# A change to a kernel

A Trainium2 kernel in raw Bass. Each change is traced through the code before it is run; then its result is given, and at the end why.

## The inputs

From the reference program:

~~~python
D_MODEL = 1024
BATCH = 1
SEQ = 256
DEPTH = 1
N_HEADS = 16
N_KV_GROUPS = 4
HEADS_PER_GROUP = N_HEADS // N_KV_GROUPS
D_QK = 96
D_V = 64
CMP_BLOCK = 32
CMP_STRIDE = 16
CMP_HIDDEN = 256
SLC_BLOCK = 64
SLC_TOPN = 16
SLC_QUERY_BLOCK = 64
WINDOW = 512
WIN_QUERY_BLOCK = 128
ATTN_SCALE = D_QK ** -0.5
FORCE_BONUS = 1e6
N_BUCKETS = 32
MAX_DISTANCE = 128
CONV_CHANNELS = D_MODEL
CONV_WIDTH = 31
PEER_HEADS = 8
PEER_NKEYS = 128
PEER_EXPERTS = PEER_NKEYS * PEER_NKEYS
PEER_DQ = 256
PEER_TOPK = 16
PEER_TOKEN_BLOCK = 128
Q_COLS = N_HEADS * D_QK
K_COLS = N_KV_GROUPS * D_QK
V_COLS = N_KV_GROUPS * D_V
NSA_GATE_COLS = 3 * N_HEADS
GLU_COLS = 2 * CONV_CHANNELS
MERGE_COLS = 2 * D_MODEL
IN_SPLITS = (Q_COLS, K_COLS, K_COLS, K_COLS, V_COLS, V_COLS, V_COLS, NSA_GATE_COLS, GLU_COLS, MERGE_COLS)
IN_COLS = sum(IN_SPLITS)
NORM_EPS = 1e-6
NEG_INF = -1e30
kernel_name = 'hybrid_nsa_conformer_peer_block'
~~~

The reference program's inputs, by name, type and shape:

~~~text
x: float32 [1, 256, 1024]
c: float32 [1, 1024]
w_ada: float32 [1, 1024, 6144]
b_ada: float32 [1, 6144]
g_pre_mix: float32 [1, 1024]
g_post_mix: float32 [1, 1024]
g_pre_ffn: float32 [1, 1024]
g_post_ffn: float32 [1, 1024]
rel_table: float32 [32, 16]
w_in: float32 [1, 1024, 7600]
cmp_w1k: float32 [1, 3072, 256]
cmp_w2k: float32 [1, 256, 96]
cmp_pos_k: float32 [1, 32, 96]
cmp_w1v: float32 [1, 2048, 256]
cmp_w2v: float32 [1, 256, 64]
cmp_pos_v: float32 [1, 32, 64]
w_attn_out: float32 [1, 1024, 1024]
conv_w: float32 [1, 31, 1, 1024]
conv_b: float32 [1, 1024]
conv_ln_g: float32 [1, 1024]
conv_ln_b: float32 [1, 1024]
w_conv_out: float32 [1, 1024, 1024]
w_out: float32 [1, 1024, 1024]
peer_wq: float32 [1, 1024, 2048]
peer_subkeys: float32 [1, 8, 2, 128, 128]
peer_u: float32 [1, 16384, 1024]
peer_v: float32 [1, 16384, 1024]
~~~

## The kernel

This version passes the check below. Parts that the changes do not touch are left out, as marked.

~~~python
from contextlib import ExitStack
import numpy as np
# ... lines 3 to 8 stand in the diff
ACT = mybir.ActivationFunctionType
AX = mybir.AxisListType.X
P = 128
D = 1024
DT = D // P
SEQ = 256
TT = SEQ // P
HEADS = 16
GROUPS = 4
REP = HEADS // GROUPS
DQK = 96
DV = 64
CMP_L = 32
CMP_ST = 16
NCMP = SEQ // CMP_ST - 1
HID = 256
SCALE = DQK ** -0.5
BUCKETS = 32
MAXDIST = 128
TAPS = 31
PADT = TAPS - 1
PH = 8
NK = 128
TOPK = 16
NE = PH * TOPK
REV = 2 * SEQ - 1
# ... lines 35 to 47 stand in the diff
    def add(self, ins):
        ins.then_inc(self.sem, 1)
        self.k += 1
        return self.n + self.k
    def link(self, ins):
        self.eng.wait_ge(self.sem, self.add(ins))
    def enter(self, i, per):
        self.base, self.per = self.n + self.k, per
        self.n, self.k = self.base + i * per, 0
    def leave(self, times):
        assert self.k == self.per, self.k
        self.n, self.k = self.base + self.per * times, 0
def build(nc, a, out):
    ctx = ExitStack()
    with ctx:
        def sb(name, shape, dt=F32):
            return ctx.enter_context(nc.sbuf_tensor(name, shape, dt))
        def sem(name):
            return ctx.enter_context(nc.semaphore(name))
        arena = sb("arena", [P, 16, D])
        ring = arena[:, 0:RING, :]
        front = arena[:, 4:8, :].rearrange("p a b -> p (a b)")
# ... lines 70 to 82 stand in the diff
        subk = kT_[:, 0:2 * PH * NK].rearrange("p (m k) -> p m k", k=NK)
        V = sb("V", [P, TT, 2 * GROUPS * DV])
        gates = sb("gates", [P, TT, 3, HEADS])
        upad = upad_.rearrange("p (j t) -> p j t", j=DT)
        y = sb("y", [P, DT, SEQ])
        yf = y[:, :, :].rearrange("p a b -> p (a b)")
        swork = yf[:, 0:512].rearrange("p (m k) -> p m k", k=NK)
        cand = yf[:, 512:1024].rearrange("p (h c) -> p h c", h=2)
        cwork = yf[:, 1024:1536].rearrange("p (h c) -> p h c", h=2)
# ... lines 92 to 101 stand in the diff
        cact = sc[:, 3072:4096]
# ... lines 103 to 109 stand in the diff
        revsb = S_[0:HEADS, 0:512]
        wide = S_[:, :].rearrange("p (j t) -> p j t", j=DT)
        junk = S_[:, :]
        PT = sb("PT", [P, 2, 512])
        tmp = PT[:, :, :].rearrange("p a b -> p (a b)")
        PcT = sb("PcT", [P, 512])
        cols = sb("cols", [P, NCOLS])
        mod = sb("mod", [P, 48])
        modst = sb("modst", [P, 8])
        A1 = sb("A1", [P, DT])
# ... lines 120 to 144 left out
        rstd = sb("rstd", [P, 8])
# ... lines 146 to 164 left out
        pb = ctx.enter_context(nc.psum_tensor("pb", [P, 8, 512], F32))
        s_x, s_c, s_cols, s_tbl, s_oh, s_small = (sem(n) for n in
                                                  ("x_in", "c_in", "cols_in", "table_in", "onehot_in", "small_in"))
        ring_in = [sem(f"ring_in{i}") for i in range(RING)]
        ada_in1 = [sem(f"ada_in1_{i}") for i in range(8)]
        ada_in = [sem(f"ada_in{i}") for i in range(8)]
# ... lines 171 to 176 stand in the diff
            sem(n) for n in ("a_evac", "a_v", "a_hk", "a_kc", "a_hv", "a_vc", "a_stdc", "a_z"))
        a_cexp, a_exp, a_pt, a_pct, a_at, a_row, a_h2T, a_q, a_wexp = (
            sem(n) for n in ("a_cexp", "a_exp", "a_pt", "a_pct", "a_at", "a_row", "a_h2T", "a_q", "a_wexp"))
        a_s = sem("a_s")
        a_turn, a_gl, a_dg = sem("a_turn"), sem("a_gl"), sem("a_dg")
        p_rev, p_cmpb, p_xT, p_mean, p_var, p_hk, p_kc, p_hv, p_vc = (
            sem(n) for n in ("p_rev", "p_cmpb", "p_xT", "p_mean", "p_var", "p_hk", "p_kc",
                             "p_hv", "p_vc"))
        p_cs, p_s, p_t, p_ct, p_o, p_at, p_ao, p_row, p_out, p_h2T, p_q, p_sc = (
            sem(n) for n in ("p_cs", "p_s", "p_t", "p_ct", "p_o", "p_at", "p_ao", "p_row", "p_out", "p_h2T",
                             "p_q", "p_sc"))
        v_chain, v_xs, v_hT, v_y, v_vec, v_pos, v_yc, v_sq, v_yn, v_zb = (
            sem(n) for n in ("v_chain", "v_xs", "v_hT", "v_y", "v_vec", "v_pos", "v_yc", "v_sq", "v_yn", "v_zb"))
        v_cs, v_csub, v_st, v_mx, v_coef, v_o, v_at, v_m, v_row, v_x2, v_h2 = (
            sem(n) for n in ("v_cs", "v_csub", "v_st", "v_mx", "v_coef", "v_o", "v_at", "v_m", "v_row", "v_x2",
                             "v_h2"))
        v_idx, v_wsub, v_cf, v_out = sem("v_idx"), sem("v_wsub"), sem("v_cf"), sem("v_out")
        u_in = [sem(f"u_in{i}") for i in range(CH)]
        v_in = [sem(f"v_in{i}") for i in range(CH)]
        u_free, v_free, g_staged, g_turn = sem("u_free"), sem("v_free"), sem("g_staged"), sem("g_turn")
        o_done = sem("o_done")
        rev_dram = nc.dram_tensor("rev_scratch", (HEADS, P, REV), F32).ap()
        def unit_keys(n):
            tt, h = divmod(n, HEADS)
            return tt, h, h // REP, h % REP, P * (tt + 1)
        NU = TT * HEADS
        block = ctx.enter_context(nc.Block())
        @block.sync
# ... lines 205 to 218 stand in the diff
            sp.dma_start(posk[:, :], a["pos_k"]).then_inc(s_small, 16)
# ... lines 220 to 226 stand in the diff
            for t in range(TT):
                sp.wait_ge(v_out, t + 1)
                sp.dma_start(out[t * P:(t + 1) * P, :], x[:, t, :]).then_inc(o_done, 16)
            sp.wait_ge(o_done, 16 * TT)
        @block.gpsimd
        def _(g):
# ... lines 233 to 235 left out
            nc.gpsimd.memset(ones[:, :], 1.0 / D).then_inc(g_const, 1)
            g_ch.link(nc.gpsimd.memset(ident[:, :], 0.0))
            nc.gpsimd.affine_select(out=ident[:, :], in_=ident[:, :], compare_op=ALU.not_equal, fill=1.0, base=0,
                                    pattern=[[-1, P]], channel_multiplier=1).then_inc(g_const, 1)
            nc.gpsimd.iota(iota16[:, :], pattern=[[1, TOPK]], base=0, channel_multiplier=0,
                           allow_small_or_imprecise_dtypes=True).then_inc(g_const, 1)
# ... lines 242 to 265 stand in the diff
                g.sem_inc(g_turn, 1)
                for b in range(SEG):
                    c = k * SEG + b
                    nc.gpsimd.tensor_copy(stage[:, b, :], idx[:, c, :]).then_inc(g_staged, 1)
                    g.wait_ge(g_staged, c + 1)
                    g.sem_inc(g_turn, 1)
                    for s in range(CH):
                        g.wait_ge(u_free, c * CH + (s + 1))
                        g.sem_inc(g_turn, 1)
# ... lines 275 to 278 left out
                    for s in range(CH):
                        g.wait_ge(v_free, c * CH + (s + 1))
                        g.sem_inc(g_turn, 1)
# ... lines 282 to 286 left out
        def _(pe):
            mm = nc.tensor.matmul
            pe.sem_inc(v_free, CH // 2)
            pe.wait_ge(g_const, 4)
            pe.wait_ge(v_xs, TT)
            for j in range(DT):
                for t in range(TT):
                    o = (j % 2) * SEQ + t * P
# ... lines 295 to 317 stand in the diff
            for t in range(TT):
                for n in range(NCMP):
# ... lines 320 to 334 stand in the diff
                last = mm(pb[:, 4, 0:SEQ], ones[:, :], y[:, k, :], start=(k == 0), stop=(k == DT - 1))
            last.then_inc(p_mean, 1)
            def hidden(bank, dk, A, B):
                for hh in range(2):
                    for l in range(CMP_L):
                        src, o = (A, l) if l < CMP_ST else (B, l)
# ... lines 341 to 347 left out
            hidden(5, DQK, kcA, kcB).then_inc(p_hk, 1)
# ... lines 349 to 359 left out
            hidden(7, DV, vcA, vcB).then_inc(p_hv, 1)
            pe.wait_ge(a_hv, 1)
            for g in range(GROUPS):
                for k in range(2):
# ... lines 364 to 376 stand in the diff
            pe.wait_ge(a_stdc, 1)
            def cmp_scores(gi):
                tt, g = divmod(gi, GROUPS)
# ... lines 380 to 392 left out
            def scores(n):
                tt, h, g, hh, keys = unit_keys(n)
                if n >= 2:
                    pe.wait_ge(v_st, n - 1)
# ... lines 397 to 409 left out
            def values(n):
# ... lines 411 to 417 left out
                bank = 6 + hh // 2
# ... lines 419 to 438 left out
            pe.wait_ge(v_at, 2 * GROUPS * TT)
            pe.wait_ge(a_pt, NU)
            pe.wait_ge(a_pct, GROUPS * TT)
            for t in range(TT):
                for jj in range(2):
                    for j in range(4):
                        last = nc.tensor.transpose(pb[:, 2 + 2 * t + jj, j * P:(j + 1) * P],
# ... lines 446 to 459 stand in the diff
                for j in range(DT):
# ... lines 461 to 474 stand in the diff
                for t in range(TT):
                    o = (j % 2) * SEQ + t * P
# ... lines 477 to 496 stand in the diff
            pe.sem_inc(v_free, CH // 2)
            def expert_chunk(t, b, c, first=False):
                for s in range(CH):
# ... lines 500 to 512 left out
        def _(act):
            fn = nc.scalar.activation
            def turn():
                act.sem_inc(a_turn, 1)
            act.wait_ge(s_c, 16)
            fn(cact, cact, ACT.Silu).then_inc(a_c, 1)
            act.wait_ge(s_x, 16)
            for t in range(TT):
                fn(xs[:, t, :], x[:, t, :], ACT.Square, accum_out=ss[:, t:t + 1]).then_inc(a_ss, 1)
            act.wait_ge(a_ss, TT)
            act.wait_ge(g_const, 4)
            fn(std[:, 0:TT], ss[:, 0:TT], ACT.Sqrt, scale=1.0 / D, bias=eps[:, :]).then_inc(a_std, 1)
            def evac(tile, s, dst, func, rows_=P):
# ... lines 526 to 538 stand in the diff
            for t in range(TT):
                o = t * NCMP * HEADS
# ... lines 541 to 560 stand in the diff
            act.wait_ge(p_kc, 1)
            fn(kcT[:, :], pb[0:DQK, 6, 0:GROUPS * NCMP], ACT.Copy).then_inc(a_kc, 1)
            act.wait_ge(p_var, 1)
            fn(stdc[:, :], pb[:, 4, SEQ:2 * SEQ], ACT.Sqrt, bias=eps[:, :]).then_inc(a_stdc, 1)
            act.wait_ge(v_yn, 1)
# ... lines 566 to 576 stand in the diff
                act.wait_ge(v_mx, n + 1)
                if gi >= 2 and hh == 0:
                    act.wait_ge(v_coef, gi - 1)
                for b in range(2):
                    fn(S[:, n % 2, b, 0:keys], S[:, n % 2, b, 0:keys], ACT.Exp, bias=nm[:, n % 2, b:b + 1],
                       accum_out=Z[:, gi % 2, hh, 1 + b:2 + b]).then_inc(a_exp, 1)
            for n in range(NU + 1):
                gi = n // REP
                if n < NU:
                    if n % REP == 0:
                        act.wait_ge(v_csub, gi + 1)
                        fn(Sc[:, :, :], Sc[:, :, :], ACT.Exp).then_inc(a_cexp, 1)
                    exps(n)
                if n >= 1:
# ... lines 591 to 595 left out
                    fn(PT[:, u % 2, 0:2 * P * (tt + 1)], pb[:, 2 + u % 2, 0:2 * P * (tt + 1)],
                       ACT.Copy).then_inc(a_pt, 1)
                if n < NU and n % REP == 1:
                    act.wait_ge(p_ct, gi + 1)
                    if gi >= 1:
                        act.wait_ge(p_o, gi * REP)
                    fn(PcT[0:NCMP, :], pb[0:NCMP, 5, :], ACT.Copy).then_inc(a_pct, 1)
# ... lines 603 to 621 stand in the diff
                act.wait_ge(a_ss, 2 * TT + t + 1)
# ... lines 623 to 634 stand in the diff
                       ACT.Copy).then_inc(a_s, 1)
            def unit_exp(k):
                act.wait_ge(v_wsub, k + 1)
                fn(wgt[:, SEG * k:SEG * (k + 1), :], wgt[:, SEG * k:SEG * (k + 1), :], ACT.Exp).then_inc(a_wexp, 1)
            unit_exp(0)
            for k in range(UNITS):
                if k + 1 < UNITS:
                    unit_exp(k + 1)
                with act.Fori(0, SEG // 2) as i:
                    for b in range(2):
                        c = i * 2 + (SEG * k + b)
                        act.wait_ge(u_free, c * CH + 2 * CH)
                        fn(gl[:, b, :], dot[:, b, :], ACT.Gelu_apprx_tanh).then_inc(a_gl, 1)
                        act.wait_ge(v_cf, c + 1)
                        for s in range(CH):
                            fn(diag[:, b, s, :], ident[:, :], ACT.Copy, scale=cf[:, b, s:s + 1]).then_inc(a_dg, 1)
            for t in range(TT):
# ... lines 652 to 655 left out
                fn(std[:, 6 + t:7 + t], ss[:, 6 + t:7 + t], ACT.Sqrt, scale=1.0 / D, bias=eps[:, :]).then_inc(a_std, 1)
        @block.vector
        def _(dve):
            V_ = nc.vector
            ch = Chain(dve, v_chain)
            dve.sem_inc(u_free, CH)
            def ada_part(i, landed, n, w=adaw):
                for s in range(8):
                    dve.wait_ge(landed[s], n * 16 + 16)
                    V_.tensor_tensor_reduce(out=w[:, s, :], in0=w[:, s, :], in1=cact, scale=1.0, scalar=0.0,
                                            op0=ALU.mult, op1=ALU.add, accum_out=modst[:, s:s + 1]
                                            ).then_inc(ada_used, 1)
                dve.wait_ge(ada_used, i * 8 + 8)
# ... lines 669 to 690 stand in the diff
                    last = V_.tensor_tensor(u, u, y[:, r * 4 + jj, :], ALU.mult)
                    n = ch.add(last)
                dve.wait_ge(v_chain, n)
                for k in range(TAPS):
                    for jj in range(4):
# ... lines 696 to 700 left out
                        else:
                            dve.wait_ge(v_chain, n - 3 + (jj if k == TAPS - 1 else 0))
                            ins = V_.scalar_tensor_tensor(out=y[:, j, :], in0=upad[:, j, k:k + SEQ], scalar=w,
                                                          in1=y[:, j, :], op0=ALU.mult, op1=ALU.add)
                        if k < TAPS - 1:
                            n = ch.add(ins)
# ... lines 707 to 717 stand in the diff
            ch.add(V_.tensor_copy(vec4[:, 2, :], mod[:, 24:32]))
            ch.link(V_.tensor_tensor(vec4[:, 3, :], mod[:, 40:48], cols[:, C_GOF:C_GOF + DT], ALU.mult))
            dve.wait_ge(a_evac, T_V)
            dve.wait_ge(s_small, 64)
            dve.wait_ge(v_hT, DT)
            for dst, src, pos, dk, o in ((kcA, kT[0:DQK, :, 0, :], posk, DQK, 0), (kcB, kT[0:DQK, :, 0, :], posk, DQK, CMP_ST),
                                         (vcA, vcT[0:DV, :, :], posv, DV, 0), (vcB, vcT[0:DV, :, :], posv, DV, CMP_ST)):
                V_.tensor_tensor(
# ... lines 726 to 728 left out
                    ALU.add).then_inc(v_pos, 1)
            dve.wait_ge(p_mean, 1)
            ch.link(V_.tensor_tensor(y[:, :, :], y[:, :, :],
                                     pb[:, 4, 0:SEQ].unsqueeze(1).broadcast_to((P, DT, SEQ)), ALU.subtract))
            V_.tensor_tensor(upad[:, :, 0:SEQ], y[:, :, :], y[:, :, :], ALU.mult).then_inc(v_sq, 1)
            dve.wait_ge(a_stdc, 1)
            ch.link(V_.reciprocal(stdc[:, :], stdc[:, :]))
# ... lines 736 to 742 stand in the diff
                dve.wait_ge(ring_used, T_CO + j + 1)
                V_.tensor_tensor(upad[:, j, 0:SEQ], pb[:, j % 4, 0:SEQ], sig[:, DT + j, :], ALU.mult).then_inc(v_zb, 1)
            dve.wait_ge(tb_in, 16)
            dve.wait_ge(a_cmpb, 1)
            dve.wait_ge(p_vc, 1)
            def cmp_logits(gi):
# ... lines 749 to 752 left out
                V_.scalar_tensor_tensor(out=Sc[:, :, :],
                                        in0=pb[:, 4, 0:REP * NCMP].rearrange("p (h n) -> p h n", h=REP),
                                        scalar=SCALE, in1=tbc[:, tt, g * REP:(g + 1) * REP, :],
                                        op0=ALU.mult, op1=ALU.add).then_inc(v_cs, 1)
                dve.wait_ge(v_cs, gi + 1)
                ch.link(V_.tensor_reduce(nmc[:, :], Sc[:, :, :], AX, ALU.max))
                V_.tensor_tensor(Sc[:, :, :], Sc[:, :, :], nmc[:, :].unsqueeze(2).broadcast_to((P, REP, NCMP)),
                                 ALU.subtract).then_inc(v_csub, 1)
# ... lines 761 to 772 left out
            def combine(gi):
# ... lines 774 to 786 left out
                for pr in range(2):
                    dve.wait_ge(v_o, 2 * gi + pr + 1)
                    o = (g * REP + 2 * pr) * DV
                    V_.tensor_reduce(attn[:, tt, o:o + 2 * DV].rearrange("p (h d) -> p h d", d=DV),
                                     otmp[:, pr, :].rearrange("p (h b d) -> p h d b", h=2, b=3),
                                     AX, ALU.add).then_inc(v_at, 1)
# ... lines 793 to 804 left out
            wide_bank = (0, 1, 6, 7)
            def row(v):
                if v:
                    dve.wait_ge(p_row, v)
# ... lines 809 to 814 stand in the diff
                dve.wait_ge(ring_used, T_AO + j + 1)
# ... lines 816 to 839 stand in the diff
                dve.wait_ge(v_chain, n)
                for m in range(n_rows):
                    ch.add(V_.max_index(idxs(m)[:, 0:8], vals(m)[:, 0:8], src(m)))
                    n = ch.add(V_.match_replace(work(m), vals(m)[:, 0:8], src(m), -3.0e38))
# ... lines 844 to 892 left out
            for k in range(UNITS):
# ... lines 894 to 897 left out
                with dve.Fori(0, SEG // 2) as i:
                    for b in range(2):
                        c = i * 2 + (SEG * k + b)
                        for s in range(CH):
                            dve.wait_ge(u_in[s], c * 16 + 16)
                            V_.tensor_tensor_reduce(out=urow[:, s, :], in0=urow[:, s, :], in1=h2[:, t, :], scale=1.0,
                                                    scalar=0.0, op0=ALU.mult, op1=ALU.add,
                                                    accum_out=dot[:, b, s:s + 1]).then_inc(u_free, 1)
                        dve.wait_ge(a_gl, c + 1)
                        V_.tensor_tensor(cf[:, b, :], gl[:, b, :], wgt[:, c, :], ALU.mult).then_inc(v_cf, 1)
            for t in range(TT):
# ... lines 909 to 915 stand in the diff
def bucket(dist):
    exact = BUCKETS // 2
    nf = np.maximum(dist, 1).astype(np.float32)
    big = exact + (np.log(nf / np.float32(exact)) / np.float32(np.log(MAXDIST / exact)) * np.float32(BUCKETS - exact)).astype(np.int32)
    b = np.where(dist < exact, dist, np.minimum(big, BUCKETS - 1))
# ... lines 921 to 981 left out
~~~

## The check

Each version is built for the chip and then run in the instruction-level simulator with its race detector on. The run must end, and the outputs must be finite and agree with the reference within bounds. A version can fail by a data race, a semaphore race, a deadlock, NaN or inf, wrong values, a read of memory that it has not written, or a refusal by the build. The simulator fills memory that was never written with NaN and refuses most reads of bytes that still belong to an earlier tile.

## Change 1, to the kernel above

~~~diff
--- before.py
+++ after.py
@@ -3,6 +3,7 @@
 import concourse.bass as bass
 from concourse import mybir
 F32 = mybir.dt.float32
+F32R = mybir.dt.float32r
 I32 = mybir.dt.int32
 U32 = mybir.dt.uint32
 ALU = mybir.AluOpType
@@ -35,13 +36,17 @@
 EPS = 1e-6
 NEG = -1e30
 RING = 4
+SPLITS = 2
+ROUND = 8
 CH = 8
 CPT = NE // CH
 SEG = 4
 UNITS = TT * CPT // SEG
 T_GLU, T_MERGE, T_GROUP, T_V, T_CO, T_AO, T_OUT, T_WQ, TILES = 0, 16, 32, 64, 72, 80, 88, 96, 112
+T_PLAIN = T_WQ + 4
 C_BADA, C_GPM, C_GOM, C_GPF, C_GOF, C_CB, C_LG, C_LB, C_CW = 0, 48, 56, 64, 72, 80, 88, 96, 104
 NCOLS = C_CW + TAPS * DT
+VHALF = (2 * GROUPS * DV + 3 * HEADS) // 2
 class Chain:
     def __init__(self, eng, sem):
         self.eng, self.sem, self.n, self.k = eng, sem, 0, 0
@@ -70,13 +75,16 @@
         upad_ = front[:, 0:DT * (PADT + SEQ)]
         vcT = front[:, DT * (PADT + SEQ):DT * (PADT + SEQ) + GROUPS * SEQ].rearrange("p (g t) -> p g t", g=GROUPS)
         adaw = arena[:, 8:16, :]
-        adaw1 = arena[:, 0:8, :]
+        adaw0 = arena[:, 0:8, :]
         w1 = arena[:, 8:16, :].rearrange("p a b -> p (a b)").rearrange("p (l n) -> p l n", n=HID)
         urow = arena[:, 8:16, :]
         def vrow(s):
             return arena[:, (s + 4) % CH, :]
         x = sb("x", [P, TT, D])
-        hT = sb("hT", [P, DT, SEQ])
+        whi = sb("whi", [P, SPLITS, D], F32R)
+        wlo = sb("wlo", [P, SPLITS, D], F32R)
+        xhi = sb("xhi", [P, DT, SEQ], F32R)
+        xlo = sb("xlo", [P, DT, SEQ], F32R)
         qT = sb("qT", [P, HEADS, SEQ])
         kT_ = sb("kT", [P, GROUPS * 3 * SEQ])
         kT = kT_[:, :].rearrange("p (g b t) -> p g b t", g=GROUPS, b=3)
@@ -92,10 +100,12 @@
         oneh = yf[:, 1536:2048].rearrange("p (e c) -> p e c", c=TOPK)
         sig = sb("sig", [P, 2 * DT, SEQ])
         h2 = sig[:, 0:8, :].rearrange("p a b -> p (a b)").rearrange("p (t d) -> p t d", t=TT)
-        tb = sb("tb", [P, HEADS, SEQ])
-        tbf = tb[:, :, :].rearrange("p a b -> p (a b)")
-        ohc = tbf[0:BUCKETS + 1, 0:NCMP * SEQ].rearrange("p (n t) -> p n t", n=NCMP)
-        rows = tbf.rearrange("p (v d) -> p v d", v=4)
+        tb = arena[:, 8:12, :].rearrange("p a b -> p (a b)").rearrange("p (h t) -> p h t", h=HEADS)
+        qf = qT[:, :, :].rearrange("p a b -> p (a b)")
+        ohc = qf[0:BUCKETS + 1, 0:NCMP * SEQ].rearrange("p (n t) -> p n t", n=NCMP)
+        rows = [qf[:, v * D:(v + 1) * D] for v in range(3)] + [V[:, :, :].rearrange("p a b -> p (a b)")]
+        query = qT[:, 0:4, :]
+        h2T = qT[:, 4:12, :]
         sc = sb("sc", [P, 4096])
         xs = sc[:, 0:2048].rearrange("p (t d) -> p t d", t=TT)
         ohr = sc[0:BUCKETS + 1, 2048:2560]
@@ -103,7 +113,6 @@
         kcA, kcB, vcA, vcB = (sc[:, 1024 * i:1024 * i + 1024].rearrange("p (g t) -> p g t", g=GROUPS)
                               for i in range(4))
         attn = xs
-        attnT = sc[:, 2048:4096].rearrange("p (j t) -> p j t", j=DT)
         ssb = sc[:, :].rearrange("p (t m k) -> p t m k", t=TT, k=NK)
         S_ = sb("S", [P, 2 * 2 * SEQ])
         S = S_[:, :].rearrange("p (u b t) -> p u b t", u=2, b=2)
@@ -171,6 +180,7 @@
         ada_more = [sem(f"ada_more{i}") for i in range(8)]
         rev_out, tb_in, w1_in, sub_in = sem("rev_out"), sem("tb_in"), sem("w1_in"), sem("sub_in")
         ring_used, ada_used = sem("ring_used"), sem("ada_used")
+        w_hi, w_lo, x_hi, x_lo = sem("w_hi"), sem("w_lo"), sem("x_hi"), sem("x_lo")
         g_const, g_rowok, g_chain = sem("g_const"), sem("g_rowok"), sem("g_chain")
         a_c, a_ss, a_std, a_rev, a_cmpb = (sem(n) for n in ("a_c", "a_ss", "a_std", "a_rev", "a_cmpb"))
         a_evac, a_v, a_hk, a_kc, a_hv, a_vc, a_stdc, a_z = (
@@ -205,14 +215,14 @@
         def _(sp):
             sp.dma_start(cact, a["c"].partition_broadcast(P)).then_inc(s_c, 16)
             for s in range(8):
-                sp.dma_start(adaw[:, s, :], a["w_ada"][s]).then_inc(ada_in[s], 16)
+                sp.dma_start(adaw0[:, s, :], a["w_ada"][s]).then_inc(ada_in[s], 16)
             sp.dma_start(cols[:, :], a["cols"]).then_inc(s_cols, 16)
             sp.dma_start(x[:, :, :], a["x"].rearrange("(t p) d -> p t d", p=P)).then_inc(s_x, 16)
             for s in range(8):
-                sp.dma_start(adaw1[:, s, :], a["w_ada"][8 + s]).then_inc(ada_in1[s], 16)
+                sp.dma_start(adaw[:, s, :], a["w_ada"][8 + s]).then_inc(ada_in1[s], 16)
             sp.dma_start(table[0:BUCKETS, :], a["rel_table"]).then_inc(s_tbl, 16)
             for s in range(RING):
-                sp.wait_ge(ada_used, 8 + s + 1)
+                sp.wait_ge(ada_used, s + 1)
                 sp.dma_start(ring[:, s, :], a["w_stream"][s]).then_inc(ring_in[s], 16)
             sp.dma_start(ohr, a["onehot_rev"]).then_inc(s_oh, 16)
             sp.dma_start(ohc, a["onehot_cmp"]).then_inc(s_oh, 16)
@@ -220,7 +230,11 @@
             sp.dma_start(posv[:, :], a["pos_v"]).then_inc(s_small, 16)
             sp.dma_start(w2k[:, :, :], a["w2k"]).then_inc(s_small, 16)
             sp.dma_start(w2v[:, :, :], a["w2v"]).then_inc(s_small, 16)
-            with sp.Fori(1, TILES // RING) as r:
+            with sp.Fori(1, T_PLAIN // RING + 1) as r:
+                for s in range(RING):
+                    sp.wait_ge(w_lo, (r - 1) * RING + s + 1)
+                    sp.dma_start(ring[:, s, :], a["w_stream"][r * RING + s]).then_inc(ring_in[s], 16)
+            with sp.Fori(T_PLAIN // RING + 1, TILES // RING) as r:
                 for s in range(RING):
                     sp.wait_ge(ring_used, (r - 1) * RING + s + 1)
                     sp.dma_start(ring[:, s, :], a["w_stream"][r * RING + s]).then_inc(ring_in[s], 16)
@@ -242,24 +256,59 @@
             g_ch.link(nc.gpsimd.memset(rowok[:, :], 1.0))
             nc.gpsimd.affine_select(out=rowok[:, :], in_=rowok[:, :], compare_op=ALU.is_ge, fill=0.0,
                                     base=-(CMP_L - 1), pattern=[[0, 1]], channel_multiplier=1).then_inc(g_rowok, 1)
+            def split_lo(slot, tile):
+                g.wait_ge(w_hi, tile + 1)
+                g.sem_inc(g_turn, 1)
+                nc.gpsimd.tensor_tensor(wlo[:, slot % SPLITS, :], ring[:, slot % RING, :],
+                                        whi[:, slot % SPLITS, :].bitcast(F32), ALU.subtract).then_inc(w_lo, 1)
+            def ada_load(i):
+                for s in range(8):
+                    g.wait_ge(ada_used, (i - 1) * 8 + s + 1)
+                    g.dma_start(adaw[:, s, :], a["w_ada"][i * 8 + s]).then_inc(ada_more[s], 16)
+            def split_rounds(first, last):
+                with g.Fori(first, last) as r:
+                    for s in range(ROUND):
+                        split_lo(s, r * ROUND + s)
+            for s in range(2):
+                split_lo(s, s)
+            ada_load(2)
+            for s in range(2, ROUND):
+                split_lo(s, s)
+            for s in range(2):
+                split_lo(s, ROUND + s)
+            ada_load(3)
+            for s in range(2, ROUND):
+                split_lo(s, ROUND + s)
+            split_rounds(2, 4)
+            ada_load(4)
             g.wait_ge(a_rev, 1)
             g.dma_start(rev_dram, revsb[:, 0:REV].unsqueeze(1).broadcast_to((HEADS, P, REV))).then_inc(rev_out, 16)
-            g.wait_ge(rev_out, 16)
-            g.wait_ge(p_cmpb, 1)
-            g.dma_start(tb[:, :, :], bass.AP(rev_dram.tensor, P - 1, [[REV - 1, P], [P * REV, HEADS], [1, SEQ]])
-                        ).then_inc(tb_in, 16)
-            with g.Fori(2, 6) as i:
-                for s in range(8):
-                    g.wait_ge(ada_used, (i - 1) * 8 + s + 1)
-                    g.sem_inc(g_turn, 1)
-                    g.dma_start(adaw[:, s, :], a["w_ada"][i * 8 + s]).then_inc(ada_more[s], 16)
+            split_rounds(4, 7)
+            ada_load(5)
+            split_rounds(7, 8)
             g.wait_ge(ada_used, 48)
             g.dma_start(w1[0:DQK, :, :], a["w1k"]).then_inc(w1_in, 16)
+            split_rounds(T_V // ROUND, T_CO // ROUND)
+            for s in range(SPLITS):
+                split_lo(s, T_CO + s)
             g.wait_ge(p_hk, 1)
             g.dma_start(w1[0:DV, :, :], a["w1v"]).then_inc(w1_in, 16)
+            g.wait_ge(rev_out, 16)
+            g.wait_ge(p_hv, 1)
+            g.dma_start(tb, bass.AP(rev_dram.tensor, P - 1, [[REV - 1, P], [P * REV, HEADS], [1, SEQ]])
+                        ).then_inc(tb_in, 16)
+            for s in range(SPLITS, ROUND):
+                split_lo(s, T_CO + s)
+            for s in range(SPLITS):
+                split_lo(s, T_AO + s)
             g.wait_ge(p_s, NU)
             g.dma_start(subk, a["subkeys"]).then_inc(sub_in, 16)
-            g.wait_ge(p_hv, 1)
+            for s in range(SPLITS, ROUND):
+                split_lo(s, T_AO + s)
+            split_rounds(T_OUT // ROUND, T_WQ // ROUND)
+            for s in range(T_PLAIN - T_WQ):
+                split_lo(s, T_WQ + s)
+            g.wait_ge(v_st, NU)
             g.wait_ge(v_m, DT)
             with g.Fori(0, UNITS) as k:
                 g.wait_ge(v_idx, k + 1)
@@ -295,23 +344,26 @@
                     last = nc.tensor.transpose(pb[:, 4 + j // 2, o:o + P], xs[:, t, j * P:(j + 1) * P], ident[:, :])
                 if j % 2:
                     last.then_inc(p_xT, 1)
-            def landed(tile):
-                pe.wait_ge(ring_in[tile % RING], 16 * (tile // RING + 1))
-            def column_tile(bank, slot, src):
+            def column_tile(bank, slot, tile):
+                w = slot % SPLITS
+                pe.wait_ge(w_hi, tile + 1)
                 for k in range(DT):
-                    last = mm(pb[:, bank, 0:SEQ], ring[:, slot, k * P:(k + 1) * P], src[:, k, :],
-                              start=(k == 0), stop=(k == DT - 1))
+                    mm(pb[:, bank, 0:SEQ], whi[:, w, k * P:(k + 1) * P], xhi[:, k, :], start=(k == 0), stop=False)
+                for k in range(DT):
+                    mm(pb[:, bank, 0:SEQ], whi[:, w, k * P:(k + 1) * P], xlo[:, k, :], start=False, stop=False)
+                pe.wait_ge(w_lo, tile + 1)
+                for k in range(DT):
+                    last = mm(pb[:, bank, 0:SEQ], wlo[:, w, k * P:(k + 1) * P], xhi[:, k, :],
+                              start=False, stop=(k == DT - 1))
                 last.then_inc(ring_used, 1)
             def column_round(r, first=False):
-                for s in range(RING):
-                    pe.wait_ge(ring_in[s], r * 16 + 16)
-                    if not first:
-                        pe.wait_ge(a_evac, (r - 1) * RING + (s + 1))
-                    column_tile(s, s, hT)
-            pe.wait_ge(v_hT, DT)
+                for s in range(ROUND):
+                    if not first or s >= 4:
+                        pe.wait_ge(a_evac, r * ROUND + (s - 3))
+                    column_tile(s % 4, s, r * ROUND + s)
+            pe.wait_ge(x_lo, DT)
             column_round(0, first=True)
-            with pe.Fori(1, T_MERGE // RING) as r:
-                column_round(r)
+            column_round(1)
             pe.wait_ge(s_tbl, 16)
             pe.wait_ge(s_oh, 32)
             mm(pb[0:HEADS, 4, :], table[:, :], ohr, start=True, stop=True).then_inc(p_rev, 1)
@@ -320,15 +372,18 @@
                     o = (t * NCMP + n) * HEADS
                     last = mm(pb[:, 5, o:o + HEADS], ohc[:, n, t * P:(t + 1) * P], table[:, :], start=True, stop=True)
             last.then_inc(p_cmpb, 1)
-            with pe.Fori(T_MERGE // RING, T_V // RING) as r:
+            with pe.Fori(T_MERGE // ROUND, T_V // ROUND) as r:
                 column_round(r)
             pe.wait_ge(a_evac, T_V)
             for k in range(DT):
-                landed(T_V + k)
+                w = k % SPLITS
+                pe.wait_ge(w_lo, T_V + k + 1)
                 for t in range(TT):
-                    h = hT[:, k, t * P:(t + 1) * P]
-                    mm(pb[:, t, :], h, ring[:, k % RING, 0:512], start=(k == 0), stop=(k == DT - 1))
-                    last = mm(pb[:, 2 + t, 0:48], h, ring[:, k % RING, 512:560], start=(k == 0), stop=(k == DT - 1))
+                    for hf in range(2):
+                        cols_ = slice(hf * VHALF, (hf + 1) * VHALF)
+                        for xp, wp in ((xhi, whi), (xlo, whi), (xhi, wlo)):
+                            last = mm(pb[:, 2 * t + hf, 0:VHALF], xp[:, k, t * P:(t + 1) * P], wp[:, w, cols_],
+                                      start=(k == 0 and xp is xhi and wp is whi), stop=(k == DT - 1 and wp is wlo))
                 last.then_inc(ring_used, 1)
             pe.wait_ge(v_y, 2)
             for k in range(DT):
@@ -364,13 +419,12 @@
                     last = mm(pb[0:NCMP, 5, g * DV:(g + 1) * DV], hidv[:, k, g * NCMP:(g + 1) * NCMP], w2v[:, k, :],
                               start=(k == 0), stop=(k == 1))
             last.then_inc(p_vc, 1)
-            pe.wait_ge(a_z, DT)
-            pe.wait_ge(a_v, 4)
-            for j in range(DT):
-                landed(T_CO + j)
+            pe.wait_ge(x_lo, 2 * DT)
+            pe.wait_ge(a_v, 6)
+            for j in range(DT):
                 if j >= 4:
                     pe.wait_ge(v_zb, j - 3)
-                column_tile(j % 4, j % RING, y)
+                column_tile(j % 4, j, T_CO + j)
             pe.wait_ge(a_kc, 1)
             pe.wait_ge(a_vc, 1)
             pe.wait_ge(v_zb, DT)
@@ -446,14 +500,13 @@
                                                    attn[:, t, (4 * jj + j) * P:(4 * jj + j + 1) * P], ident[:, :])
                     last.then_inc(p_at, 1)
             wide_bank = (0, 1, 6, 7)
-            pe.wait_ge(a_at, 4)
+            pe.wait_ge(x_lo, 2 * DT + 4)
             pe.wait_ge(v_o, 2 * GROUPS * TT)
             for j in range(DT):
-                landed(T_AO + j)
                 if j >= 4:
                     pe.wait_ge(v_m, j - 3)
-                column_tile(wide_bank[j % 4], j % RING, attnT)
-            for v in range(4):
+                column_tile(wide_bank[j % 4], j, T_AO + j)
+            def row(v):
                 pe.wait_ge(v_row, v + 1)
                 if v >= 2:
                     pe.wait_ge(a_row, v - 1)
@@ -461,14 +514,21 @@
                     last = mm(pb[:, 2 + 2 * (v % 2) + j // 4, (j % 4) * P:(j % 4 + 1) * P], wide[:, j, :], ident[:, :],
                               start=True, stop=True)
                 last.then_inc(p_row, 1)
-            pe.wait_ge(v_m, DT)
+            for v in range(2):
+                row(v)
             for k in range(DT):
-                landed(T_OUT + k)
+                w = k % SPLITS
+                pe.wait_ge(x_lo, 2 * DT + 4 + k + 1)
+                pe.wait_ge(w_lo, T_OUT + k + 1)
                 for t in range(TT):
                     for hf in range(2):
-                        last = mm(pb[:, 6 * t + hf, :], y[:, k, t * P:(t + 1) * P],
-                                  ring[:, k % RING, hf * 512:(hf + 1) * 512], start=(k == 0), stop=(k == DT - 1))
+                        cols_ = slice(hf * 512, (hf + 1) * 512)
+                        for xp, wp in ((xhi, whi), (xlo, whi), (xhi, wlo)):
+                            last = mm(pb[:, 6 * t + hf, :], xp[:, k, t * P:(t + 1) * P], wp[:, w, cols_],
+                                      start=(k == 0 and xp is xhi and wp is whi), stop=(k == DT - 1 and wp is wlo))
                 last.then_inc(ring_used, 1)
+            for v in range(2, 4):
+                row(v)
             pe.wait_ge(v_h2, TT)
             pe.wait_ge(a_row, 4)
             for j in range(DT):
@@ -477,20 +537,28 @@
                     last = nc.tensor.transpose(pb[:, 2 + j // 2, o:o + P], h2[:, t, j * P:(j + 1) * P], ident[:, :])
                 if j % 2:
                     last.then_inc(p_h2T, 1)
-            pe.wait_ge(a_h2T, 4)
+            pe.wait_ge(x_lo, 3 * DT + 8)
             pe.wait_ge(sub_in, 16)
             for m in range(2 * PH + 1):
                 if m < 2 * PH:
-                    landed(T_WQ + m)
                     if m >= 2:
                         pe.wait_ge(a_q, m - 1)
-                    column_tile(m % 2, m % RING, hT)
+                    if T_WQ + m < T_PLAIN:
+                        column_tile(m % 2, m, T_WQ + m)
+                    else:
+                        pe.wait_ge(ring_in[m % RING], 16 * ((T_WQ + m) // RING + 1))
+                        if T_WQ + m == T_PLAIN:
+                            pe.wait_ge(a_h2T, 4)
+                        for k in range(DT):
+                            last = mm(pb[:, m % 2, 0:SEQ], ring[:, m % RING, k * P:(k + 1) * P], h2T[:, k, :],
+                                      start=(k == 0), stop=(k == DT - 1))
+                        last.then_inc(ring_used, 1)
                 if m >= 1:
                     pe.wait_ge(a_q, m)
                     if m >= 3:
                         pe.wait_ge(a_s, m - 2)
                     for t in range(TT):
-                        last = mm(pb[:, 2 + (m - 1) % 2, t * NK:(t + 1) * NK], qT[:, m - 1, t * P:(t + 1) * P],
+                        last = mm(pb[:, 2 + (m - 1) % 2, t * NK:(t + 1) * NK], query[:, (m - 1) % 4, t * P:(t + 1) * P],
                                   subk[:, m - 1, :], start=True, stop=True)
                     last.then_inc(p_sc, 1)
             pe.wait_ge(ring_used, TILES)
@@ -526,13 +594,26 @@
                 act.wait_ge(ring_used, tile + (s + 1))
                 turn()
                 fn(dst, pb[0:rows_, s % 4, 0:SEQ], func).then_inc(a_evac, 1)
-            act.wait_ge(v_hT, DT)
-            with act.Fori(0, T_MERGE // RING) as r:
-                for s in range(RING):
+            def split_hi(slot, tile):
+                act.wait_ge(ring_in[slot % RING], tile_landed(slot, tile))
+                if not isinstance(tile, int) or tile >= SPLITS:
+                    act.wait_ge(ring_used, tile + (1 - SPLITS))
+                turn()
+                fn(whi[:, slot % SPLITS, :], ring[:, slot % RING, :], ACT.Copy).then_inc(w_hi, 1)
+            def tile_landed(slot, tile):
+                return (tile - slot % RING) * (16 // RING) + 16
+            split_hi(0, 0)
+            split_hi(1, 1)
+            for j in range(DT):
+                act.wait_ge(v_hT, j + 1)
+                fn(xhi[:, j, :], y[:, j, :], ACT.Copy).then_inc(x_hi, 1)
+            with act.Fori(0, T_MERGE // ROUND) as r:
+                for s in range(ROUND):
+                    split_hi(s + SPLITS, r * ROUND + (s + SPLITS))
                     if s % 2 == 0:
-                        evac(r * RING, s, upad[:, r * 2 + s // 2, PADT:PADT + SEQ], ACT.Copy)
+                        evac(r * ROUND, s, upad[:, r * 4 + s // 2, PADT:PADT + SEQ], ACT.Copy)
                     else:
-                        evac(r * RING, s, y[:, r * 2 + s // 2, :], ACT.Sigmoid)
+                        evac(r * ROUND, s, y[:, r * 4 + s // 2, :], ACT.Sigmoid)
             act.wait_ge(p_rev, 1)
             fn(revsb, pb[0:HEADS, 4, :], ACT.Copy).then_inc(a_rev, 1)
             act.wait_ge(p_cmpb, 1)
@@ -541,20 +622,27 @@
                 last = fn(tbc[:, t, :, :],
                           pb[:, 5, o:o + NCMP * HEADS].rearrange("p (n h) -> p h n", n=NCMP), ACT.Copy)
             last.then_inc(a_cmpb, 1)
-            with act.Fori(0, (T_GROUP - T_MERGE) // RING) as r:
-                for s in range(RING):
-                    evac(r * RING + T_MERGE, s, sig[:, r * RING + s, :], ACT.Sigmoid)
+            with act.Fori(0, (T_GROUP - T_MERGE) // ROUND) as r:
+                for s in range(ROUND):
+                    split_hi(s + SPLITS, r * ROUND + (s + SPLITS + T_MERGE))
+                    evac(r * ROUND + T_MERGE, s, sig[:, r * ROUND + s, :], ACT.Sigmoid)
             with act.Fori(0, GROUPS) as g:
-                for s in range(REP):
-                    evac(g * 8 + T_GROUP, s, qT[0:DQK, g * REP + s, :], ACT.Copy, DQK)
-                for s in range(REP, 7):
-                    evac(g * 8 + T_GROUP, s, kT[0:DQK, g, s - REP, :], ACT.Copy, DQK)
-                evac(g * 8 + T_GROUP, 7, vcT[0:DV, g, :], ACT.Copy, DV)
+                for s in range(ROUND):
+                    split_hi(s + SPLITS, g * ROUND + (s + SPLITS + T_GROUP))
+                    if s < REP:
+                        evac(g * ROUND + T_GROUP, s, qT[0:DQK, g * REP + s, :], ACT.Copy, DQK)
+                    elif s < ROUND - 1:
+                        evac(g * ROUND + T_GROUP, s, kT[0:DQK, g, s - REP, :], ACT.Copy, DQK)
+                    else:
+                        evac(g * ROUND + T_GROUP, s, vcT[0:DV, g, :], ACT.Copy, DV)
+            for s in range(ROUND):
+                split_hi(s + SPLITS, T_V + s + SPLITS)
             act.wait_ge(ring_used, T_CO)
             for t in range(TT):
-                fn(V[:, t, :], pb[:, t, :], ACT.Copy).then_inc(a_v, 1)
-            for t in range(TT):
-                fn(gates[:, t, :, :], pb[:, 2 + t, 0:48], ACT.Sigmoid).then_inc(a_v, 1)
+                fn(V[:, t, 0:VHALF], pb[:, 2 * t, 0:VHALF], ACT.Copy).then_inc(a_v, 1)
+                fn(V[:, t, VHALF:512], pb[:, 2 * t + 1, 0:512 - VHALF], ACT.Copy).then_inc(a_v, 1)
+            for t in range(TT):
+                fn(gates[:, t, :, :], pb[:, 2 * t + 1, 512 - VHALF:VHALF], ACT.Sigmoid).then_inc(a_v, 1)
             act.wait_ge(p_hk, 1)
             fn(hidk[:, :, 0:GROUPS * NCMP], pb[:, 5, 0:P].rearrange("p (a b) -> p a b", a=2)[:, :, 0:GROUPS * NCMP],
                ACT.Gelu_apprx_tanh).then_inc(a_hk, 1)
@@ -566,11 +654,16 @@
             for j in range(DT):
                 fn(y[:, j, :], y[:, j, :], ACT.Silu, scale=cols[:, C_LG + j:C_LG + j + 1],
                    bias=cols[:, C_LB + j:C_LB + j + 1]).then_inc(a_z, 1)
+            for j in range(DT):
+                act.wait_ge(a_z, j + 1)
+                fn(xhi[:, j, :], y[:, j, :], ACT.Copy).then_inc(x_hi, 1)
             act.wait_ge(p_hv, 1)
             fn(hidv[:, :, 0:GROUPS * NCMP], pb[:, 7, 0:P].rearrange("p (a b) -> p a b", a=2)[:, :, 0:GROUPS * NCMP],
                ACT.Gelu_apprx_tanh).then_inc(a_hv, 1)
             act.wait_ge(p_vc, 1)
             fn(vcv[:, :], pb[0:NCMP, 5, 0:GROUPS * DV], ACT.Copy).then_inc(a_vc, 1)
+            for s in range(ROUND):
+                split_hi(s + SPLITS, T_CO + s + SPLITS)
             def exps(n):
                 tt, h, g, hh, keys = unit_keys(n)
                 gi = n // REP
@@ -603,19 +696,31 @@
             for t in range(TT):
                 for jj in range(2):
                     act.wait_ge(p_at, 2 * t + jj + 1)
-                    fn(attnT[:, 4 * jj:4 * jj + 4, t * P:(t + 1) * P],
-                       pb[:, 2 + 2 * t + jj, :].rearrange("p (j t) -> p j t", j=4), ACT.Copy).then_inc(a_at, 1)
-            for v in range(4):
+                    fn(xhi[:, 4 * jj:4 * jj + 4, t * P:(t + 1) * P],
+                       pb[:, 2 + 2 * t + jj, :].rearrange("p (j t) -> p j t", j=4), ACT.Copy).then_inc(x_hi, 1)
+            for s in range(ROUND):
+                split_hi(s + SPLITS, T_AO + s + SPLITS)
+            act.wait_ge(ring_used, T_OUT)
+            for j in range(DT):
+                act.wait_ge(v_m, j + 1)
+                fn(xhi[:, j, :], y[:, j, :], ACT.Copy).then_inc(x_hi, 1)
+            def row(v):
                 act.wait_ge(p_row, v + 1)
-                fn(rows[:, v, :], pb[:, 2 + 2 * (v % 2):4 + 2 * (v % 2), :].rearrange("p a b -> p (a b)"),
+                fn(rows[v], pb[:, 2 + 2 * (v % 2):4 + 2 * (v % 2), :].rearrange("p a b -> p (a b)"),
                    ACT.Copy).then_inc(a_row, 1)
+            for v in range(2):
+                row(v)
+            for s in range(ROUND):
+                split_hi(s + SPLITS, T_OUT + s + SPLITS)
             act.wait_ge(ring_used, T_WQ)
-            act.wait_ge(p_row, 4)
+            act.wait_ge(p_row, 2)
             for t in range(TT):
                 fn(junk, pb[:, 6 * t:6 * t + 2, :].rearrange("p a b -> p (a b)"), ACT.Square,
                    accum_out=ss[:, 2 + t:3 + t]).then_inc(a_ss, 1)
                 act.wait_ge(a_ss, TT + t + 1)
             fn(std[:, 2:4], ss[:, 2:4], ACT.Sqrt, scale=1.0 / D, bias=eps[:, :]).then_inc(a_std, 1)
+            for v in range(2, 4):
+                row(v)
             for t in range(TT):
                 act.wait_ge(v_x2, t + 1)
                 fn(junk, x[:, t, :], ACT.Square, accum_out=ss[:, 4 + t:5 + t]).then_inc(a_ss, 1)
@@ -623,12 +728,18 @@
             fn(std[:, 4:6], ss[:, 4:6], ACT.Sqrt, scale=1.0 / D, bias=eps[:, :]).then_inc(a_std, 1)
             for b in range(4):
                 act.wait_ge(p_h2T, b + 1)
-                fn(hT[:, 2 * b:2 * b + 2, :], pb[:, 2 + b, :].rearrange("p (a t) -> p a t", a=2),
+                fn(xhi[:, 2 * b:2 * b + 2, :], pb[:, 2 + b, :].rearrange("p (a t) -> p a t", a=2),
+                   ACT.Copy).then_inc(x_hi, 1)
+            for b in range(4):
+                act.wait_ge(x_lo, 3 * DT + 4 + b + 1)
+                fn(h2T[:, 2 * b:2 * b + 2, :], pb[:, 2 + b, :].rearrange("p (a t) -> p a t", a=2),
                    ACT.Copy).then_inc(a_h2T, 1)
             for m in range(2 * PH + 1):
                 if m < 2 * PH:
+                    if T_WQ + m + SPLITS < T_PLAIN:
+                        split_hi(m + SPLITS, T_WQ + m + SPLITS)
                     act.wait_ge(ring_used, T_WQ + m + 1)
-                    fn(qT[:, m, :], pb[:, m % 2, 0:SEQ], ACT.Copy).then_inc(a_q, 1)
+                    fn(query[:, m % 4, :], pb[:, m % 2, 0:SEQ], ACT.Copy).then_inc(a_q, 1)
                 if m >= 1:
                     act.wait_ge(p_sc, m)
                     fn(ssb[:, :, m - 1, :], pb[:, 2 + (m - 1) % 2, 0:TT * NK].rearrange("p (t k) -> p t k", t=TT),
@@ -669,22 +780,29 @@
                 ch.link(V_.tensor_tensor(mod[:, bass.ds(i * 8, 8)], modst[:, :], cols[:, bass.ds(i * 8 + C_BADA, 8)], ALU.add))
             dve.wait_ge(a_c, 1)
             dve.wait_ge(s_cols, 16)
-            ada_part(0, ada_in, 0)
+            ada_part(0, ada_in, 0, adaw0)
             dve.wait_ge(a_std, 1)
             ch.link(V_.reciprocal(rstd[:, 0:TT], std[:, 0:TT]))
             for t in range(TT):
                 V_.tensor_scalar(xs[:, t, :], x[:, t, :], rstd[:, t:t + 1], None, ALU.mult).then_inc(v_xs, 1)
-            ada_part(1, ada_in1, 0, adaw1)
+            ada_part(1, ada_in1, 0)
+            def split_x(j, n):
+                dve.wait_ge(x_hi, n + 1)
+                V_.tensor_tensor(xlo[:, j, :], y[:, j, :], xhi[:, j, :].bitcast(F32), ALU.subtract).then_inc(x_lo, 1)
             ch.link(V_.scalar_tensor_tensor(out=A1[:, :], in0=mod[:, 8:16], scalar=1.0, in1=cols[:, C_GPM:C_GPM + DT],
                                             op0=ALU.add, op1=ALU.mult))
             for j in range(DT):
                 dve.wait_ge(p_xT, j // 2 + 1)
                 o = (j % 2) * SEQ
-                V_.tensor_scalar(hT[:, j, :], pb[:, 4 + j // 2, o:o + SEQ], A1[:, j:j + 1], mod[:, j:j + 1],
+                V_.tensor_scalar(y[:, j, :], pb[:, 4 + j // 2, o:o + SEQ], A1[:, j:j + 1], mod[:, j:j + 1],
                                  ALU.mult, ALU.add).then_inc(v_hT, 1)
+                if j:
+                    split_x(j - 1, j - 1)
+            split_x(DT - 1, DT - 1)
             ch.link(V_.memset(upad[:, :, 0:PADT], 0.0))
+            ada_part(2, ada_more, 0)
             with dve.Fori(0, 2) as r:
-                ch.enter(r, 4 * TAPS + 4 - 4)
+                ch.enter(r, 4 * TAPS + 4 - 4 + 1)
                 for jj in range(4):
                     dve.wait_ge(a_evac, r * 8 + (2 * jj + 2))
                     u = upad[:, r * 4 + jj, PADT:PADT + SEQ]
@@ -707,11 +825,9 @@
                         elif jj == 3:
                             ins.then_inc(v_y, 1)
                 dve.wait_ge(v_y, r + 1)
+                ada_part(r + 3, ada_more, r + 1)
             ch.leave(2)
-            with dve.Fori(2, 6) as i:
-                ch.enter(i - 2, 1)
-                ada_part(i, ada_more, i - 2)
-            ch.leave(4)
+            ada_part(5, ada_more, 3)
             ch.add(V_.tensor_tensor(vec4[:, 0, :], mod[:, 16:24], cols[:, C_GOM:C_GOM + DT], ALU.mult))
             ch.add(V_.scalar_tensor_tensor(out=vec4[:, 1, :], in0=mod[:, 32:40], scalar=1.0,
                                            in1=cols[:, C_GPF:C_GPF + DT], op0=ALU.add, op1=ALU.mult))
@@ -736,7 +852,9 @@
             dve.wait_ge(v_sq, 1)
             V_.tensor_tensor(y[:, :, :], y[:, :, :], stdc[:, :].unsqueeze(1).broadcast_to((P, DT, SEQ)),
                              ALU.mult).then_inc(v_yn, 1)
-            dve.wait_ge(a_v, 4)
+            for j in range(DT):
+                split_x(j, DT + j)
+            dve.wait_ge(a_v, 6)
             dve.wait_ge(g_rowok, 1)
             ch.add(V_.tensor_scalar(gates[:, 0, 0, :], gates[:, 0, 0, :], rowok[:, :], None, ALU.mult))
             for j in range(DT):
@@ -809,6 +927,12 @@
                 else:
                     dve.wait_ge(p_t, NU)
                 V_.tensor_copy(wide, vec4[:, v, :].unsqueeze(2).broadcast_to((P, DT, P))).then_inc(v_row, 1)
+            for t in range(TT):
+                for jj in range(2):
+                    dve.wait_ge(x_hi, 2 * DT + 2 * t + jj + 1)
+                    part = (slice(None), slice(4 * jj, 4 * jj + 4), slice(t * P, (t + 1) * P))
+                    V_.tensor_tensor(xlo[part], pb[:, 2 + 2 * t + jj, :].rearrange("p (j t) -> p j t", j=4),
+                                     xhi[part].bitcast(F32), ALU.subtract).then_inc(x_lo, 1)
             row(0)
             dve.wait_ge(p_o, NU)
             for j in range(DT):
@@ -816,24 +940,32 @@
                 ch.link(V_.tensor_tensor(tmp[:, 0:SEQ], pb[:, wide_bank[j % 4], 0:SEQ], sig[:, j, :], ALU.mult))
                 V_.tensor_tensor(y[:, j, :], tmp[:, 0:SEQ], upad[:, j, 0:SEQ], ALU.add).then_inc(v_m, 1)
                 dve.wait_ge(v_m, j + 1)
-            for v in range(1, 4):
+            row(1)
+            for j in range(DT):
+                split_x(j, 2 * DT + 4 + j)
+            for v in range(2, 4):
                 row(v)
-            dve.wait_ge(a_row, 4)
+            dve.wait_ge(a_row, 1)
             dve.wait_ge(a_std, 2)
             ch.link(V_.reciprocal(rstd[:, 2:4], std[:, 2:4]))
             for t in range(TT):
                 ch.link(V_.scalar_tensor_tensor(out=tmp, in0=pb[:, 6 * t:6 * t + 2, :].rearrange("p a b -> p (a b)"),
-                                                scalar=rstd[:, 2 + t:3 + t], in1=rows[:, 0, :],
+                                                scalar=rstd[:, 2 + t:3 + t], in1=rows[0],
                                                 op0=ALU.mult, op1=ALU.mult))
                 V_.tensor_tensor(x[:, t, :], x[:, t, :], tmp, ALU.add).then_inc(v_x2, 1)
                 dve.wait_ge(v_x2, t + 1)
             dve.wait_ge(a_std, 3)
+            dve.wait_ge(a_row, 4)
             ch.link(V_.reciprocal(rstd[:, 4:6], std[:, 4:6]))
             for t in range(TT):
                 ch.link(V_.scalar_tensor_tensor(out=h2[:, t, :], in0=x[:, t, :], scalar=rstd[:, 4 + t:5 + t],
-                                                in1=rows[:, 1, :], op0=ALU.mult, op1=ALU.mult))
-                V_.tensor_tensor(h2[:, t, :], h2[:, t, :], rows[:, 2, :], ALU.add).then_inc(v_h2, 1)
+                                                in1=rows[1], op0=ALU.mult, op1=ALU.mult))
+                V_.tensor_tensor(h2[:, t, :], h2[:, t, :], rows[2], ALU.add).then_inc(v_h2, 1)
             dve.wait_ge(v_h2, TT)
+            for b in range(4):
+                dve.wait_ge(x_hi, 3 * DT + 4 + b + 1)
+                V_.tensor_tensor(xlo[:, 2 * b:2 * b + 2, :], pb[:, 2 + b, :].rearrange("p (a t) -> p a t", a=2),
+                                 xhi[:, 2 * b:2 * b + 2, :].bitcast(F32), ALU.subtract).then_inc(x_lo, 1)
             def top16(n_rows, src, work, vals, idxs):
                 for m in range(n_rows):
                     n = ch.add(V_.max(vals(m)[:, 0:8], src(m)))
@@ -909,7 +1041,7 @@
                 dve.wait_ge(a_std, 4 + t)
                 ch.link(V_.reciprocal(rstd[:, 6 + t:7 + t], std[:, 6 + t:7 + t]))
                 ch.link(V_.scalar_tensor_tensor(out=tmp, in0=pb[:, 4 + 2 * t:6 + 2 * t, :].rearrange("p a b -> p (a b)"),
-                                                scalar=rstd[:, 6 + t:7 + t], in1=rows[:, 3, :],
+                                                scalar=rstd[:, 6 + t:7 + t], in1=rows[3],
                                                 op0=ALU.mult, op1=ALU.mult))
                 V_.tensor_tensor(x[:, t, :], x[:, t, :], tmp, ALU.add).then_inc(v_out, 1)
                 dve.wait_ge(v_out, t + 1)
~~~

### Trace

**Step 1. The hunks in order.**
- Constants: `F32R`, `SPLITS = 2`, `ROUND = 8`, `T_PLAIN = 100`, `VHALF = 280`.
- Buffers: `adaw0` names arena 0:8. `hT` goes; `whi`, `wlo`, `xhi`, `xlo` come (8 KiB each). `tb` moves to arena 8:12, `ohc` and three `rows` to `qT`, `rows[3]` to `V`. `query`/`h2T` are qT 0:4/4:12. `attnT` goes.
- Semaphores `w_hi`, `w_lo`, `x_hi`, `x_lo` are added.
- SP: the ring refills wait on `w_lo` up to `T_PLAIN`, then on `ring_used`.
- GpSimd: `split_lo`, `ada_load`, reordered w1, tb and subkeys loads, a new `v_st` wait.
- PE: three-product tiles (in `column_round` on banks 0-3), V in banks 0-3 by halves, rows 0-1 before T_OUT and rows 2-3 after, the T_WQ tiles below `T_PLAIN` from split operands and the rest from h2T.
- ACT: `split_hi`, `xhi` copies, rows in two pairs, the square wait changed from `p_row` 4 to 2.
- DVE: hT into `y`, `split_x`, ada parts moved, chain count +1, rows split around `split_x`, `a_row` waits changed.

**Step 2. Space.** The printed change adds 32 KiB and removes 8 (`hT`) and 16 (`tb`): +8 KiB. The large printed tensors come to about 188 KiB; lines 120 to 144 and 146 to 164 are left out, so no total can be formed against the roughly 208 KiB usable on trn2 (the Trainium skill, "SBUF — State Buffer"). This stays a residual doubt.

**Step 3. Do the split counts cover every tile?** `split_hi` handles 0,1; then 2..17, 18..33, 34..65; then 66..73, 74..81, 82..89, 90..97; and m = 0,1 give 98,99. `split_lo` handles 0..15, rounds 2-3 (16..31), 4-6 (32..55), 7 (56..63), 8 (64..71), 72..79, 80..87, 88..95, 96..99. Both reach 100. The landing value for tile 5 is (5-1)*4+16 = 32, its slot's second load. SP's first loop ends at r = 25, waiting for `w_lo` 100 and loading tile 103; the second loads 104..111, first wait `ring_used` 101. Counts agree.

**Step 4. Can a split slot be overwritten while PE reads it?** Tile t waits `ring_used, tile + (1 - SPLITS)` = t-1, so tile t-2 is done. `wlo` inherits that order through `w_hi`. A ring slot is refilled only after `w_lo`, which follows the ACT read. Closed.

**Step 5. Is `y` safe as the home of hT?** The first sigmoid evacuation into `y[:, 0, :]` waits `ring_used` 2. PE starts behind `pe.wait_ge(x_lo, DT)`, by which time the DVE has finished reading y, and each `x_lo` follows its `x_hi`. Closed. PSUM reuse: tile 8 needs `a_evac` 5, which covers tile 4 in bank 0.

**Step 6. Modulation loads.** Part 2 waits for 16, r = 0 runs part 3 with 32, r = 1 part 4 with 48, part 5 waits for 64. Loads 2, 3, 4, 5 give those values. The chain per trip is 4 multiplies + 30*4 + 1 link = 125 = `4 * TAPS + 4 - 4 + 1`. Could GpSimd stall PE in a cycle? `ada_load(3)` needs part 2, which needs load 2, issued after only two splits and the DVE's xlo work, which needs no tile. `ada_load(4)` needs the r = 0 convolution, fed by tiles 0..7, already split. No cycle.

**Step 7. The moved `tb`.** It overlaps `w1`. The DMA waits `p_hv`, after both hidden products have read w1. Later urow gathers stand behind `g.wait_ge(v_st, NU)`; the body incrementing `v_st` is not printed, so the exact instruction reading tb is unseen. `ohc` in qT is read before `p_cmpb`, which ACT waits for before evacuating into qT.

**Step 8. x_hi/x_lo after attention.** Counts run 8, 16, 20, 28, 32 on both. DVE reads bank 2 only after ACT's read of it, while ACT may be in bank 3; "PSUM — Partial Sum Buffer" in the Trainium skill says different banks run clean. `xhi` is rewritten for T_OUT after `act.wait_ge(ring_used, T_OUT)`. V halves: 280 and 232 columns of V, with gates at 232:280, 48 wide. These fit.

**Step 9. The row hunks, traced across engines.** Printed unchanged:
`wide = S_[:, :].rearrange("p (j t) -> p j t", j=DT)` and `junk = S_[:, :]`. Both span the same 1024 words per partition.

- v = 0: DVE writes wide, PE row(0) raises `p_row` to 1.
- v = 1: DVE waits `p_row` 1, writes wide; PE row(1) raises `p_row` to 2.
- DVE then runs eight `split_x` and row(2): waits `p_row` 2, writes wide, `v_row` 3.
- PE runs T_OUT. It waits `x_lo` up to 28 and `w_lo`, then raises `ring_used` to 96. Only afterwards comes `for v in range(2, 4): row(v)`, where row(2) reads wide as its stationary operand.
- ACT, after rows 0 and 1 and the T_OUT splits, has `act.wait_ge(ring_used, T_WQ)`, `act.wait_ge(p_row, 2)`, then `fn(junk, pb[:, 6 * t:6 * t + 2, :]..., ACT.Square, accum_out=...)`.

Is the junk write ordered with row(2)'s use of S_? The old `act.wait_ge(p_row, 4)` put it after every read of wide. Now `p_row` 2 covers only rows 0 and 1. `ring_used` 96 is raised before PE issues row(2).

**Step 10. Could another edge close it?** DVE's row(2) copy needs only `p_row` 2. The last `x_lo` (28) precedes that copy in DVE program order, so PE reaching 96 says nothing about `v_row` 3. ACT waits on no `v_row` before the squares, and its `p_row` 3 wait stands in row(2), after them. Neither DVE nor PE waits for `a_ss` before touching wide: DVE row(3) waits `p_row` 3 and PE row(2) waits `v_row` 3 and `a_row` 1. So ACT's write of S_ is unordered with DVE's write of it and with PE's read of it, for t = 0 and t = 1. In likely timing DVE fills wide during T_OUT, then ACT replaces it with squares as PE transposes it, which would also spoil row 2.

**Step 11. Remaining places.** `rows[0]` is read before query overwrites it, since query follows `v_h2`. h2T overwrites rows 1 and 2 only after `x_lo` 29, which follows h2. `query[m % 4]` is safe: ACT has passed `p_sc` m-1 before writing slot m % 4. Tile 100 waits `a_h2T` 4. DVE's early `a_row` 1 covers `rows[0]`, and `a_row` 4 precedes rows 1 and 2. DVE's row(3) blocks until PE finishes T_OUT, whose inputs are all issued already, so there is no deadlock.

**Step 12. Weighing.** The missing order on `S_` holds on every schedule, with no semaphore path between the accesses, and a race detector should report it before the final comparison. Wrong values would rank next as its consequence. Space is only a residual doubt. The forecast is a data race between the ACT squares into `junk` and the DVE/PE use of `wide` for row 2.

Verdict before the run: it fails with a data race (chance of passing: 4 in 100).

### Result

The version failed with a data race.

~~~text
RaceCondition: Single-core race (core 0)
WRITE(S) without proper synchronization with prior op READ(S) which is PE instruction #2666, but this WRITE is only synchronized with PE instructions through #2665.
Prior Instruction I-3117 :  PE Matmult wait:S[a_row]>=1 out=[dt.float32@pb_set+1024:[[4096, 128], [1, 128]]] in=[dt.float32@ident_set:[[128, 128], [1, 128]], dt.float32@S_set:[[1024, 128], [1, 128]]] start_tensor_calc=True stop_tensor_calc=True tile_size=(128, 128) tile_position=(0, 0) 
Current Instruction I-4754 : ACT Activation wait:S[p_row]>=2 out=[dt.float32@S_set:[[1024, 128], [1, 1024]], dt.float32@ss_set+2:[[8, 128], [1, 1]]] in=[dt.float32@pb_set:[[4096, 128], [1, 1024]], 0, 1, 0] func=ActivationFunctionType.Square  update:S[a_ss]++1
~~~

## Trying a fix

Step 9 found it: I-4754 is the `junk` square behind `p_row` 2; I-3117, PE #2666, is row(2)'s first product, reading `S_` into bank 2. The square needs every row's read behind it; `p_row` 4 covers rows 2 and 3, and DVE's copies through `v_row`.

~~~diff
--- before.py
+++ after.py
@@ -714,5 +714,5 @@
                 split_hi(s + SPLITS, T_OUT + s + SPLITS)
             act.wait_ge(ring_used, T_WQ)
-            act.wait_ge(p_row, 2)
+            act.wait_ge(p_row, 4)
             for t in range(TT):
                 fn(junk, pb[:, 6 * t:6 * t + 2, :].rearrange("p a b -> p (a b)"), ACT.Square,
~~~

PE's `p_row` 4 follows its last read of `wide`, and each DVE copy reaches PE through `v_row`, so both squares come last on `S_`. The longer wait cannot close a cycle: PE rows 2 and 3 need only `a_row` 1 and 2, given before the squares, and DVE's copies need no square. No buffer or count changes. The residual risk is a second fault in the moved `tb` or the split operands, hidden behind this one. Chance of passing: 85 in 100.

The patched version passed the check.

The run confirms that waiting for `p_row` 4 cures the race in the check; the patched version was not run on a chip. It gives up the overlap of the squares with rows 2 and 3; sending just these two squares to `tmp` would likely keep it. Two slips: PE's rows also wait for `pe.wait_ge(v_row, v + 1)`, and `fn(junk, x[:, t, :], ACT.Square` writes `S_` later still.

## Why change 1 failed

Scratch output that shares bytes with live data must be ordered against every other instruction's conflicting access to those bytes, here by a wait's count that puts it after the last read of `wide`. In the passing kernel `act.wait_ge(p_row, 4)` supplied that order.

A run on a chip could go wrong too: the Trainium skill ("Trainium Architecture — The Big Picture") says engines run in parallel and synchronize only through semaphores. Squares landing after DVE's copy and before or during PE's read would corrupt `rows[2]`.

The trace in hindsight. Steps 9 and 10 decided it, and both hold. One clause of step 6 is false: load 2 "issued after only two splits and the DVE's xlo work". `ada_load(2)` waits for `ada_used` 9 to 16, raised by part 1, which precedes `split_x`; the no-cycle conclusion stands. Step 11 is false in calling T_OUT's inputs "all issued already": the splits of tiles 90 to 95 wait for `ring_used` 89 to 94, which T_OUT itself raises. None of them waits for DVE's row(3), so its finding of no deadlock stands. Step 2's space total and step 7's reader of `tb` rested on left-out lines. Since the patched version differs from the failing one in a single wait, its pass settles space, deadlock and the `tb` move in the check.

To carry over. When a reordering lowers a semaphore wait, list every buffer that the instructions behind it read or write, scratch outputs and aliases included, and check that the lower count, or some other order, still keeps them apart from every conflicting access to those bytes.
